# A change to a kernel

A Trainium2 kernel in Tile for eight cores. Each change is traced through the code before it is run; then its result is given, and at the end why.

## The inputs

From the reference program:

~~~python
D_MODEL = 1024
BATCH = 1
SEQ = 512
DEPTH = 1
EPS = 1e-6
CONV_WIDTH = D_MODEL
CONV_K = 3
GDN_HEADS = 8
GDN_DK = 128
GDN_DV = 128
GDN_CONV_K = 4
GDN_CHUNK = 64
GDN_QK = GDN_HEADS * GDN_DK
GDN_VW = GDN_HEADS * GDN_DV
D_FF = 256 * ((8 * D_MODEL // 3 + 255) // 256)
FFN_CONV_K = 3
IN_SPLITS = (CONV_WIDTH, CONV_WIDTH, CONV_WIDTH, GDN_QK, GDN_QK, GDN_VW, GDN_VW, GDN_HEADS, GDN_HEADS, D_MODEL, D_MODEL)
IN_WIDTH = sum(IN_SPLITS)
kernel_name = "hybrid_shortconv_gdn_gated_merge_convffn"
_drawn_inputs = setup_float32
def setup_float32(seed: int = 0) -> dict:
    key = jax.random.key(0)
    ks = jax.random.split(key, 16)
    f32 = jnp.float32
    nrm = lambda k, shape, scale: jax.random.normal(k, shape, f32) * scale
    x = jax.random.normal(ks[0], (BATCH, SEQ, D_MODEL), f32)
    norm_mix_g = 1.0 + nrm(ks[1], (DEPTH, D_MODEL), 0.02)
    w_in = nrm(ks[2], (DEPTH, D_MODEL, IN_WIDTH), D_MODEL ** -0.5)
    conv_a_w = nrm(ks[3], (DEPTH, CONV_K, CONV_WIDTH), CONV_K ** -0.5)
    gdn_conv_w = nrm(ks[4], (DEPTH, GDN_CONV_K, 2 * GDN_QK + GDN_VW), GDN_CONV_K ** -0.5)
    gdn_A_log = jnp.log(jax.random.uniform(ks[5], (DEPTH, GDN_HEADS), f32, 1.0, 16.0))
    dt = jnp.exp(jax.random.uniform(ks[6], (DEPTH, GDN_HEADS), f32, np.log(1e-3), np.log(1e-1)))
    gdn_dt_bias = dt + jnp.log(-jnp.expm1(-dt))
    gdn_norm_g = 1.0 + nrm(ks[7], (DEPTH, GDN_DV), 0.02)
    w_a_out = nrm(ks[8], (DEPTH, CONV_WIDTH, D_MODEL), CONV_WIDTH ** -0.5)
    w_b_out = nrm(ks[9], (DEPTH, GDN_VW, D_MODEL), GDN_VW ** -0.5)
    w_o = nrm(ks[10], (DEPTH, D_MODEL, D_MODEL), D_MODEL ** -0.5)
    norm_ffn_g = 1.0 + nrm(ks[11], (DEPTH, D_MODEL), 0.02)
    w_up = nrm(ks[12], (DEPTH, D_MODEL, 2 * D_FF), D_MODEL ** -0.5)
    ffn_conv_w = nrm(ks[13], (DEPTH, FFN_CONV_K, 2 * D_FF), FFN_CONV_K ** -0.5)
    w_down = nrm(ks[14], (DEPTH, D_FF, D_MODEL), D_FF ** -0.5)
    norm_final_g = 1.0 + nrm(ks[15], (D_MODEL,), 0.02)
    return {"x": x, "norm_mix_g": norm_mix_g, "w_in": w_in, "conv_a_w": conv_a_w,
            "gdn_conv_w": gdn_conv_w, "gdn_A_log": gdn_A_log, "gdn_dt_bias": gdn_dt_bias,
            "gdn_norm_g": gdn_norm_g, "w_a_out": w_a_out, "w_b_out": w_b_out, "w_o": w_o,
            "norm_ffn_g": norm_ffn_g, "w_up": w_up, "ffn_conv_w": ffn_conv_w, "w_down": w_down,
            "norm_final_g": norm_final_g}
def setup_float32(seed=0):
    import zlib
    import numpy as np
    out = dict(_drawn_inputs(seed))
    spreads = {}
    factors = {'gdn_norm_g': 8.0, 'norm_ffn_g': 4.185, 'norm_final_g': 2.856}
    for name, (base, spread) in spreads.items():
        noise = np.random.default_rng([zlib.crc32(name.encode()), seed]).standard_normal(out[name].shape)
        drawn = base * np.exp(spread * noise) if base else spread * noise
        out[name] = __import__('jax').numpy.asarray(drawn.astype(out[name].dtype))
    for name, factor in factors.items():
        out[name] = (out[name] * factor).astype(out[name].dtype)
    return out
def setup_inputs():
    return {k: jnp.asarray(v).astype(jnp.bfloat16) for k, v in setup_float32(0).items()}
~~~

## The kernel

This version passes the check below.

~~~python
import concourse.tile as tile
import concourse.bass as bass
from concourse import mybir
from concourse.libnrt import PhysicalAddress
from concourse.replica_groups import get_dma_mask_from_physical, logical_to_physical_core_id
BF = mybir.dt.bfloat16
F32 = mybir.dt.float32
AF = mybir.ActivationFunctionType
OP = mybir.AluOpType
GROUPS = [list(range(8))]
EPS = 1e-6
FF = 352
FT = ((0, 128), (128, 128), (256, 96))
def input_shard_spec():
    return {}
def kernel(tc, ins, outs):
    nc = tc.nc
    with tc.manual_schedule():
        _body(tc, nc, ins, outs)
def _body(tc, nc, ins, outs):
    V, S, P, T, Q = nc.vector, nc.scalar, nc.gpsimd, nc.tensor, nc.sync
    mm = T.matmul
    with tc.sbuf_pool(name="sb", bufs=1) as sb, tc.psum_pool(name="ps", bufs=8) as pp:
        def st(name, shape, dt=BF):
            return sb.tile(shape, dt, name=name)
        def t2k(name, shape, dt=F32):
            return sb.tile(shape, dt, name=name, tag="t2k", bufs=13)
        def t1k(name, shape, dt=BF):
            return sb.tile(shape, dt, name=name, tag="t1k", bufs=30)
        def bank(name, dt=F32):
            return pp.tile([128, 512 if dt == F32 else 1024], dt, name=name, tag="ps")
        def after(dma, dep):
            tc.add_manual_dep(dma.ins, dep.ins.name, mybir.DependencyInfo(mybir.DependencyClass.Sync, mybir.DependencyReason.DATA), reason="pace")
        blk = lambda t, b: t[:, b * 128:(b + 1) * 128]
        f4 = lambda t: t[:].rearrange("p b s -> p (b s)")
        v8 = lambda t: t.rearrange("p (s f) -> p s f", f=64)
        def bc(m):
            return m.unsqueeze(1).to_broadcast([128, 4, 128])
        S.preload_act_table_set("natural_log_exp_and_others")
        x = ins["x"]
        xs = sb.tile([128, 4, 1024], BF, name="xs", tag="big8")
        for b in range(4):
            Q.dma_start(out=xs[:, b, :], in_=x[0, b * 128:(b + 1) * 128, :])
        prm0 = st("prm0", [8, 128])
        prm1 = st("prm1", [8, 128])
        prm2 = st("prm2", [16, 128])
        S.dma_start(out=prm0[:], in_=ins["norm_mix_g"][0].rearrange("(k p) -> k p", p=128))
        S.dma_start(out=prm1[:], in_=ins["norm_ffn_g"][0].rearrange("(k p) -> k p", p=128))
        S.dma_start(out=prm2[15:16, :], in_=ins["gdn_norm_g"][0:1, :])
        warm = t1k("warm", [128, 512])
        V.memset(warm[:], 0.0)
        ident = st("ident", [128, 128])
        P.memset(ident[:], 1.0)
        P.affine_select(ident[:], ident[:], [[-1, 128]], OP.is_equal, 0.0, base=0, channel_multiplier=1)
        onesb = st("onesb", [128, 128])
        V.memset(onesb[:], 1.0)
        epst = st("epst", [128, 1], F32)
        V.memset(epst[:], EPS)
        nhalf = st("nhalf", [128, 4], F32)
        V.memset(nhalf[:], -0.5)
        pads = {}
        for n in ("kp", "qp", "vp"):
            pads[n] = st(n, [128, 515])
            V.memset(pads[n][:, 0:3], 0.0)
        up_ = st("up_", [128, 514])
        V.memset(up_[:, 0:2], 0.0)
        pads["up_"] = up_
        pid = Q.partition_id()
        w_in = ins["w_in"][0].rearrange("(k p) c -> p k c", p=128)
        def load_w(name, col):
            t = t2k(name, [128, 8, 128], BF)
            Q.dma_start(out=t[:], in_=w_in[:, :, bass.ds(pid * 128 + col, 128)])
            return t
        wk = load_w("wk", 4096)
        wab = st("wab", [128, 8, 16])
        Q.dma_start(out=wab[:], in_=w_in[:, :, 7168:7184])
        wq = load_w("wq", 3072)
        wv = load_w("wv", 5120)
        wz = load_w("wz", 6144)
        wcg = load_w("wcg", 1024)
        wxv = load_w("wxv", 2048)
        wbg = load_w("wbg", 0)
        wg = st("wg", [128, 8, 256])
        Q.dma_start(out=wg[:], in_=w_in[:, :, bass.ds(pid * 256 + 7184, 256)])
        pidp = P.partition_id()
        prm3 = st("prm3", [6, FF])
        gcw = ins["gdn_conv_w"][0].rearrange("t (g c) -> t g c", c=1024)
        P.dma_start(out=prm2[0:12, :], in_=gcw[:, :, bass.ds(pidp * 128, 128)])
        P.dma_start(out=prm2[12:15, :], in_=ins["conv_a_w"][0][:, bass.ds(pidp * 128, 128)])
        alog = st("alog", [128, 1])
        dtb = st("dtb", [128, 1])
        P.dma_start(out=dtb[:], in_=ins["gdn_dt_bias"][0, bass.ds(pidp, 1)].partition_broadcast(128))
        P.dma_start(out=alog[:], in_=ins["gdn_A_log"][0, bass.ds(pidp, 1)].partition_broadcast(128))
        every = st("every", [128, 8, 512])
        def mask(name, inside, outside, *conds):
            t = st(name, [128, 128])
            P.memset(t[:], inside)
            for size, base, up in conds:
                sg = 1 if up else -1
                P.affine_select(t[:], t[:], [[-sg * size, 128 // size], [0, size]] if size > 1 else [[-sg, 128]], OP.is_ge, outside, base=-sg * base, channel_multiplier=sg)
            return t[:]
        tri = mask("tri", 1.0, 0.0, (1, 0, False))
        posm = mask("posm", 0.0, 1e30, (1, 1, True))
        negm = mask("negm", 0.0, -1e30, (1, 0, False))
        m1 = mask("m1", 1.0, 0.0, (2, 1, False), (1, 1, True))
        xrow = st("xrow", [128, 1, 1024])
        def load_sq(name, key):
            ts = []
            src = ins[key][0].rearrange("(k p) c -> p k c", p=128)
            for h in range(4):
                t = sb.tile([128, 2, 1024], BF, name=f"{name}{h}", tag="wbig", bufs=15)
                Q.dma_start(out=t[:], in_=src[:, 2 * h:2 * h + 2, :])
                ts += [t[:, 0, :], t[:, 1, :]]
            return ts
        wa = load_sq("wa", "w_a_out")
        wb = load_sq("wb", "w_b_out")
        wo = load_sq("wo", "w_o")
        wu = st("wu", [128, 8, 2 * FF])
        gfin = st("gfin", [128, 256])
        def load_wu(i, h, dep):
            wup = ins["w_up"][0].rearrange("(k p) c -> p k c", p=128)
            after(Q.dma_start(out=wu[:, 4 * h:4 * h + 4, i * FF:(i + 1) * FF], in_=wup[:, 4 * h:4 * h + 4, bass.ds(pid * FF + i * 2816, FF)]), dep)
        wd = {}
        wdn = ins["w_down"][0].rearrange("(r f) c -> f r c", f=FF)
        wd_list = [(t, h, a) for t in range(3) for h in range(4) for a in range(2)]
        wd_tile = {}
        def load_wd(cnt, dep=None, pair=True):
            while cnt > 0:
                t, h, a = wd_list.pop(0)
                o, n = FT[t]
                if a == 0:
                    wd_tile[t, h] = sb.tile([128, 2, 1024], BF, name=f"wd{t}_{h}", tag="wbig", bufs=15)
                w_ = wd_tile[t, h]
                e_ = a + 1
                if a == 0 and pair and cnt >= 2:
                    wd_list.pop(0)
                    e_ = 2
                d = Q.dma_start(out=w_[0:n, a:e_], in_=wdn[o:o + n, 2 * h + a:2 * h + e_, :])
                if dep is not None:
                    after(d, dep)
                for c in range(a, e_):
                    wd[t, 2 * h + c] = w_[0:n, c, :]
                cnt -= e_ - a
        load_wd(3)
        pw = bank("pw")
        def warm_pe(n):
            for _ in range(n):
                mm(pw[:], warm[:, 0:128], warm[:], start=True, stop=True)
        warm_pe(4)
        prmT0 = st("prmT0", [128, 8], F32)
        xT = sb.tile([128, 4, 8, 128], BF, name="xT", tag="bigx")
        ss = st("ss", [128, 4], F32)
        r = st("r", [128, 4], F32)
        rhi = st("rhi", [128, 4])
        rlo = st("rlo", [128, 4])
        junk = st("junk", [128, 1024])
        prmT2 = st("prmT2", [128, 16], F32)
        dg = st("dg", [128, 12, 128])
        KT, QT, VT, CT = (1, 4, 7, 10), (0, 3, 6, 9), (2, 5, 8, 11), (12, 13, 14)
        junk3 = st("junk3", [128, 1024])
        V.scalar_tensor_tensor(junk3[:], xs[:, 0, :], 1.0 / 1024, xs[:, 0, :], OP.mult, OP.mult, accum_out=ss[:, 0:1])
        for b in range(1, 4):
            S.activation(junk[:], xs[:, b, :], AF.Square, scale=1.0 / 32, accum_out=ss[:, b:b + 1])
        S.activation(r[:], ss[:], AF.Ln, bias=epst[:])
        S.activation(r[:], r[:], AF.Exp, scale=-0.5)
        eA = st("eA", [128, 1], F32)
        S.activation(eA[:], alog[:], AF.Exp)
        for b in range(4):
            pth = []
            for hf in range(2):
                if b >= 2 or hf == 0:
                    pt = bank(f"ptx{b}{hf}", BF)
                pth.append(pt)
                for k in range(4 * hf, 4 * hf + 4):
                    T.transpose(pt[:, k * 128:(k + 1) * 128], xs[:, b, k * 128:(k + 1) * 128], ident[:])
            if b == 0:
                p0 = bank("pt0", BF)
                T.transpose(p0[:, 0:8], prm0[:], ident[0:8, 0:8])
                V.tensor_copy(prmT0[:], p0[:, 0:8])
            for hf in range(2):
                k0 = 4 * hf
                if b == 3 and hf == 0:
                    V.tensor_copy(rhi[:], r[:])
                    V.tensor_tensor(rlo[:], r[:], rhi[:], OP.subtract)
                if b == 3 and hf == 1:
                    for k in range(4, 8):
                        S.mul(xT[:, b, k, :], pth[1][:, k * 128:(k + 1) * 128], prmT0[:, k:k + 1])
                else:
                    V.tensor_tensor(xT[:, b, k0:k0 + 4, :], pth[hf][:, k0 * 128:(k0 + 4) * 128].rearrange("p (k s) -> p k s", s=128), prmT0[:, k0:k0 + 4].unsqueeze(2).to_broadcast([128, 4, 128]), OP.mult)
            if b == 1:
                p2 = bank("pt2", BF)
                T.transpose(p2[:, 0:16], prm2[0:16, :], ident[0:16, 0:16])
                V.tensor_copy(prmT2[:], p2[:, 0:16])
        for a in KT:
            P.tensor_scalar(dg[:, a, :], ident[:], prmT2[:, a:a + 1], None, OP.mult)
        I4 = t1k("I4", [128, 4, 128])
        P.tensor_copy(I4[:], bc(ident[:]))
        m2 = mask("m2", 1.0, 0.0, (8, 7, False), (2, 2, True))
        m8 = mask("m8", 1.0, 0.0, (32, 31, False), (8, 8, True))
        m32 = mask("m32", 1.0, 0.0, (32, 32, True))
        pk = bank("pk")
        pab = bank("pab")
        pabv = pab[:, 0:64].rearrange("p (b c) -> p b c", c=16)
        prb = bank("prb")
        for b in range(4):
            if b == 3:
                for n in range(4):
                    mm(blk(prb, n), rhi[:, n:n + 1].to_broadcast([128, 128]), ident[:], start=True, stop=False)
                    mm(blk(prb, n), rlo[:, n:n + 1].to_broadcast([128, 128]), ident[:], start=False, stop=True)
            def k_mm():
                for k in range(8):
                    mm(blk(pk, b), wk[:, k, :], xT[:, b, k, :], start=(k == 0), stop=(k == 7))
            if b < 3:
                k_mm()
            for k in range(8):
                mm(pabv[:, b, :], xT[:, b, k, :], wab[:, k, :], start=(k == 0), stop=(k == 7))
            if b == 3:
                k_mm()
        rbc = st("rbc", [128, 512], F32)
        S.copy(rbc[:], prb[:])
        def scaled(dst, ps):
            V.tensor_tensor(pads[dst][:, 3:], ps[:], rbc[:], OP.mult)
        dtf = st("dtf", [128, 1], F32)
        V.tensor_copy(dtf[:], dtb[:])
        pidv = V.partition_id()
        ab = st("ab", [128, 2, 4], F32)
        for h in range(2):
            V.tensor_tensor(ab[:, h, :].unsqueeze(2), pabv[:, :, bass.ds(pidv + 8 * h, 1)], r[:].unsqueeze(2), OP.mult)
        za = st("za", [128, 4], F32)
        V.tensor_scalar(za[:], ab[:, 0, :], dtf[:], None, OP.add)
        scaled("kp", pk)
        aba = st("aba", [128, 4], F32)
        ea = st("ea", [128, 4], F32)
        la = st("la", [128, 4], F32)
        eb = st("eb", [128, 4], F32)
        S.activation(aba[:], za[:], AF.Abs)
        S.activation(ea[:], aba[:], AF.Exp, scale=-1.0)
        S.activation(eb[:], ab[:, 1, :], AF.Exp, scale=-1.0)
        S.activation(la[:], ea[:], AF.Ln, bias=1.0)
        S.preload_act_table_set("exp_and_others")
        for a in VT:
            V.tensor_scalar(dg[:, a, :], ident[:], prmT2[:, a:a + 1], None, OP.mult)
        sp = st("sp", [128, 4], F32)
        V.scalar_tensor_tensor(sp[:], za[:], 0.0, la[:], OP.max, OP.add)
        g = st("g", [128, 4], F32)
        V.tensor_scalar(g[:], sp[:], eA[:], -1.0, OP.mult, OP.mult)
        ghi = st("ghi", [128, 4])
        glo = st("glo", [128, 4])
        V.tensor_copy(ghi[:], g[:])
        V.tensor_tensor(glo[:], g[:], ghi[:], OP.subtract)
        beta = st("beta", [128, 4], F32)
        V.tensor_scalar(eb[:], eb[:], 1.0, None, OP.add)
        V.reciprocal(beta[:], eb[:])
        r2 = t2k("r2", [128, 512])
        P.tensor_tensor(r2[:], rbc[:], rbc[:], OP.mult)
        P.tensor_copy(xrow[:], xs[:, bass.ds(pidp // 2, 1), :])
        rcv = st("rcv", [128, 8, 64])
        rcg = st("rcg", [128, 8, 2, 64])
        orc = st("orc", [128, 8, 64])
        rb2 = st("rb2", [128, 8, 64])
        arc = [st(f"ar{t}", [128, 8, 64]) for t in range(3)]
        hT = sb.tile([128, 8, 8, 64], BF, name="hT", tag="big8")
        shared = [rcv[:], rcg[:], orc[:], hT[:], rb2[:]] + [a[:] for a in arc] + [every[:]]
        with tc.collective(replica_groups=GROUPS, shared_outs=shared, sems=16) as cc:
            _main(locals())
class _NS:
    pass
def _main(env):
    e = _NS()
    e.__dict__.update(env)
    tc, nc, cc, bank, st, t1k, t2k, mm, blk, v8, f4, bc, load_wd = e.tc, e.nc, e.cc, e.bank, e.st, e.t1k, e.t2k, e.mm, e.blk, e.v8, e.f4, e.bc, e.load_wd
    V, S, P, T, Q = nc.vector, nc.scalar, nc.gpsimd, nc.tensor, nc.sync
    ident, onesb, rbc, r, r2, pads, dg, xT = e.ident, e.onesb, e.rbc, e.r, e.r2, e.pads, e.dg, e.xT
    rcv, rcg, orc, hT, rb2, arc, every = e.rcv, e.rcg, e.orc, e.hT, e.rb2, e.arc, e.every
    sems = list(cc.sems)
    def exchange(out, in_, **kw):
        s = sems.pop(0)
        inc = cc.remote_dma_broadcast_einops(out, in_, remote_sem=s, **kw)
        cc.wait_inc(s, inc, acquire=[out])
    A2A = "R p S f -> S p R f"
    box = {}
    def lazy(name, dt=F32):
        def f():
            if name not in box:
                box[name] = bank(name, dt)
            return box[name]
        return f
    pend = []
    def flush():
        while pend:
            pend.pop(0)()
    def proj_units(w, c0, psn, done):
        def u(k):
            def f():
                mm(lazy(psn)()[:], w[:, k, c0:c0 + 128], xT[:, :, k, :], start=(k == 0), stop=(k == 7))
                if k == 7:
                    pend.append(done)
            return f
        return [u(k) for k in range(8)]
    qT = st("qT", [128, 512])
    qsq = t1k("qsq", [128, 512])
    qd = st("qd", [128, 512])
    vs = st("vs", [128, 4, 128])
    vb = st("vb", [128, 4, 128])
    zs = st("zs", [128, 4, 128])
    e2 = st("e2", [128, 4], F32)
    AT = st("AT", [128, 4, 128])
    kT = st("kT", [128, 512])
    DT = st("DT", [128, 4, 128])
    eGbc = st("eGbc", [128, 512])
    kbg = st("kbg", [128, 4, 128])
    kdec = st("kdec", [128, 4, 128])
    rkb = st("rkb", [128, 4], F32)
    kgs = st("kgs", [128, 4], F32)
    eG = st("eG", [128, 12], F32)
    pay = st("pay", [128, 8, 64])
    payg = st("payg", [128, 8, 2, 64])
    cg2 = t2k("cg2", [128, 512])
    bgt = t1k("bgt", [128, 512])
    prmT1 = st("prmT1", [128, 8], F32)
    prmT1h = st("prmT1h", [128, 8], F32)
    ident2 = st("ident2", [128, 64])
    sel4 = st("sel4", [4, 128])
    gf4 = st("gf4", [4, 256])
    prmT3 = st("prmT3", [128, 18], F32)
    cqs = [t1k(f"cq{j}", [128, 512]) for j in range(4)]
    def q_tap(j):
        def f():
            S.mul(cqs[j][:], pads["qp"][:, j:j + 512], e.prmT2[:, 3 * j:3 * j + 1])
            if j in (1, 3):
                P.tensor_tensor(cqs[j][:], cqs[j][:], cqs[j - 1][:], OP.add)
            if j == 3:
                P.tensor_tensor(cqs[3][:], cqs[3][:], cqs[1][:], OP.add)
        return f
    def q_silu():
        S.activation(qT[:], cqs[3][:], AF.Silu)
        P.tensor_tensor(qd[:], qT[:], eGbc[:], OP.mult)
    def qsq_op():
        V.tensor_tensor(qsq[:], qT[:], qT[:], OP.mult)
    def vs_op():
        S.activation(f4(vs), box["cv"][:], AF.Silu)
        for n in range(4):
            P.tensor_scalar(vb[:, n, :], vs[:, n, :], rkb[:, n:n + 1], None, OP.mult)
    def zs_op():
        for n in range(4):
            S.activation(zs[:, n, :], blk(box["pz"], n), AF.Silu, scale=r[:, n:n + 1])
    def v_unit(b):
        def f():
            for j, a in enumerate(e.VT):
                mm(blk(lazy("cv")(), b), pads["vp"][:, j + b * 128:j + b * 128 + 128], dg[:, a, :], start=(j == 0), stop=(j == 3))
        return f
    def z_unit(b, hf):
        def f():
            for k in range(4 * hf, 4 * hf + 4):
                mm(blk(lazy("pz")(), b), xT[:, b, k, :], e.wz[:, k, :], start=(k == 0), stop=(k == 7))
        return f
    def kn_unit():
        pkn = box["pkn"] = bank("pkn", BF)
        for b in range(4):
            T.transpose(blk(pkn, b), blk(kT, b), ident[:])
    def kn_kbg():
        for b in range(4):
            V.tensor_scalar(kbg[:, b, :], blk(box["pkn"], b), kgs[:, b:b + 1], None, OP.mult)
    def kn_kdec():
        for b in range(4):
            V.tensor_scalar(kdec[:, b, :], blk(box["pkn"], b), eG[:, 8 + b:9 + b], None, OP.mult)
    def qq_unit():
        psq = bank("psq")
        for b in range(4):
            mm(psq[:, b:b + 1], blk(qsq, b), onesb[:, 0:1], start=True, stop=True)
        V.tensor_scalar(e2[:], psq[:, 0:4], EPS, EPS * 128.0, OP.add, OP.mult)
    def kq_unit():
        pkq = bank("pkq")
        for b in range(4):
            mm(blk(pkq, b), blk(kT, b), blk(qT, b), start=True, stop=True)
        V.tensor_tensor(f4(AT), pkq[:], f4(DT), OP.mult)
    def cg_done():
        V.tensor_tensor(cg2[:], box["pcg"][:], r2[:], OP.mult)
    ca = [t1k(f"ca{j}", [128, 512]) for j in range(3)]
    def xv_done():
        V.tensor_tensor(e.up_[:, 2:], box["pxv"][:], cg2[:], OP.mult)
    def ca_mul(j):
        return lambda: S.mul(ca[j][:], e.up_[:, j:j + 512], e.prmT2[:, 12 + j:13 + j])
    def ca_add(j):
        V.tensor_tensor(ca[j][:], ca[j][:], ca[j - 1][:], OP.add)
    def bg_done():
        V.tensor_tensor(bgt[:], box["pbg"][:], rbc[:], OP.mult)
        box["pay"] = V.tensor_tensor(pay[:], v8(ca[2][:]), v8(bgt[:]), OP.mult)
    def g_done(i):
        def f():
            gx = t2k(f"gx{i}", [128, 512])
            V.tensor_tensor(gx[:], box[f"pg{i}"][:], rbc[:], OP.mult)
            box["th"] = S.activation(payg[:, :, i, :], v8(gx[:]), AF.Tanh, scale=0.5)
        return f
    def send_gates():
        exchange(rcg[:].rearrange("p r a f -> p r (a f)"), payg[:].rearrange("p s a f -> p s (a f)"), rearrange=A2A)
        e.load_wu(0, 1, box["th"])
        e.load_wu(1, 0, box["th"])
        e.load_wu(1, 1, box["th"])
        load_wd(1)
    def misc_unit():
        pt = bank("pt3", BF)
        for j in range(2):
            T.transpose(pt[:, 6 * j:6 * j + 6], blk(e.prm3, j), ident[0:6, 0:6])
        T.transpose(pt[:, 64:72], e.prm1[:], ident[0:8, 0:8])
        pf = bank("pt4")
        for h in range(2):
            i = 3 * (1 - h)
            mm(pf[h * 64:h * 64 + 64, 0:3], e.prm3[:, 256:320], ident[0:6, i:i + 3], start=True, stop=True, tile_position=(0, h * 64))
        for h in range(4):
            i = 3 * (1 - h % 2)
            mm(pf[h * 32:h * 32 + 32, 3:6], e.prm3[:, 320:352], ident[0:6, i:i + 3], start=True, stop=True, tile_position=(0, h * 32))
        def done():
            V.tensor_copy(prmT3[:, 0:12], pt[:, 0:12])
            V.tensor_copy(prmT3[:, 12:18], pf[:, 0:6])
            V.tensor_copy(prmT1[:], pt[:, 64:72])
            P.tensor_scalar(prmT1h[:], prmT1[:], 0.5, None, OP.mult)
            P.memset(every[:], 0.0)
        pend.append(done)
    first = []
    def mix_mm(ps, w, rhs, ms, ks, start, stop):
        for m in ms:
            for k in ks:
                i = mm(ps[:, (m % 4) * 64:(m % 4 + 1) * 64], w[k][:, m * 128:(m + 1) * 128], rhs(k), start=(start and k == ks[0] and m == ms[0]), stop=(stop and k == ks[-1] and m == ms[-1]))
                first.append(i)
    K8 = list(range(8))
    v42 = lambda t: t.rearrange("p (r t f) -> p r t f", t=2, f=64)
    t1 = t2k("t1", [128, 512])
    def ya_unit(h, j):
        def f():
            ps = lazy(f"pya{h}")()
            m = 4 * h + j
            for k in K8:
                mm(ps[:, j * 64:(j + 1) * 64], e.wa[k][:, m * 128:(m + 1) * 128], rcv[:, k, :], start=(k == 0), stop=(k == 7))
            if j == 3:
                box[f"ya{h}"] = ps
        return f
    def fl(f):
        def g():
            flush()
            f()
        return g
    units = []
    units += proj_units(e.wq, 0, "pq", lambda: e.scaled("qp", box["pq"]))
    units += proj_units(e.wv, 0, "pv", lambda: e.scaled("vp", box["pv"]))
    units += proj_units(e.wcg, 0, "pcg", cg_done)
    units += [kn_unit]
    units += [v_unit(b) for b in range(4)]
    units += proj_units(e.wxv, 0, "pxv", xv_done)
    units += [z_unit(b, h) for b in range(4) for h in range(2)]
    units += proj_units(e.wbg, 0, "pbg", bg_done)
    units += proj_units(e.wg, 0, "pg0", g_done(0))
    units += proj_units(e.wg, 128, "pg1", g_done(1))
    units += [misc_unit]
    units += [ya_unit(h, j) for h in range(2) for j in range(4)]
    units = units[::-1]
    def fill(n):
        while n > 0 and units:
            units.pop()()
            n -= 1
    fill(4)
    pck = bank("pck")
    for j, a in enumerate(e.KT):
        mm(pck[:], dg[:, a, :], pads["kp"][:, j:j + 512], start=(j == 0), stop=(j == 3))
    thk = t1k("thk", [128, 512])
    S.activation(thk[:], pck[:], AF.Tanh, scale=0.5)
    V.scalar_tensor_tensor(kT[:], thk[:], 1.0, pck[:], OP.add, OP.mult)
    fill(2)
    ghi, glo = e.ghi, e.glo
    pG = bank("pG")
    for i, gg in enumerate((ghi, glo)):
        mm(pG[:, 0:4], e.tri, gg[:], start=(i == 0), stop=(i == 1))
    for i, gg in enumerate((ghi, glo)):
        mm(pG[:, 4:8], onesb[:], gg[:], start=(i == 0), stop=(i == 1))
    pGb = bank("pGb")
    for b in range(4):
        for i, gg in enumerate((ghi, glo)):
            mm(blk(pGb, b), gg[:, b:b + 1].to_broadcast([128, 128]), e.tri, start=(i == 0), stop=(i == 1))
    G = st("G", [128, 8], F32)
    V.tensor_copy(G[:], pG[:, 0:8])
    dd = t2k("dd", [128, 4, 128])
    dt_ = t2k("dt_", [128, 4, 128])
    pGbv = pGb[:].rearrange("p (b s) -> p b s", b=4)
    gd = st("gd", [128, 4], F32)
    ksq = t1k("ksq", [128, 512])
    for b in range(4):
        V.scalar_tensor_tensor(dd[:, b, :], pGbv[:, b, :], G[:, b:b + 1], e.posm, OP.subtract, OP.max)
        if b == 1:
            V.tensor_tensor(ksq[:], kT[:], kT[:], OP.mult)
    V.tensor_tensor(gd[:], G[:, 4:8], G[:, 0:4], OP.subtract)
    D = t1k("D", [128, 4, 128])
    S.activation(D[:], dd[:], AF.Exp, scale=-1.0)
    S.activation(eGbc[:], pGb[:], AF.Exp)
    S.activation(eG[:, 0:8], G[:], AF.Exp)
    S.activation(eG[:, 8:12], gd[:], AF.Exp)
    fill(3)
    pkk = bank("pkk")
    for b in range(4):
        mm(blk(pkk, b), blk(kT, b), blk(kT, b), start=True, stop=True)
    fill(2)
    pss = bank("pss")
    for b in range(4):
        mm(pss[:, b:b + 1], ksq[:, b * 128:(b + 1) * 128], onesb[:, 0:1], start=True, stop=True)
    sse = st("sse", [128, 4], F32)
    V.tensor_scalar(sse[:], pss[:, 0:4], 4.0 * EPS, None, OP.add)
    rk2 = st("rk2", [128, 4], F32)
    V.reciprocal(rk2[:], sse[:])
    rk = st("rk", [128, 4], F32)
    cneg = st("cneg", [128, 4], F32)
    V.scalar_tensor_tensor(cneg[:], rk2[:], -1.0, e.beta[:], OP.mult, OP.mult)
    L = t1k("L", [128, 4, 128])
    for b in range(4):
        V.scalar_tensor_tensor(L[:, b, :], blk(pkk, b), cneg[:, b:b + 1], D[:, b, :], OP.mult, OP.mult)
    Lf = [t1k(f"Lf{a}", [128, 4, 128]) for a in range(4)]
    V.tensor_tensor(Lf[0][:], L[:], bc(e.m1), OP.mult)
    P.tensor_tensor(rk[:], sse[:], e.nhalf[:], OP.pow)
    P.tensor_tensor(Lf[2][:], L[:], bc(e.m8), OP.mult)
    P.tensor_tensor(Lf[3][:], L[:], bc(e.m32), OP.mult)
    flush()
    fill(9)
    I4 = e.I4
    pV = bank("pV")
    mm(pV[:], ident[:], f4(I4), start=True, stop=False)
    for b in range(4):
        mm(blk(pV, b), Lf[0][:, b, :], ident[:], start=False, stop=(b == 3))
    Vm = t1k("Vm0", [128, 4, 128])
    S.copy(f4(Vm), pV[:])
    V.tensor_tensor(Lf[1][:], L[:], bc(e.m2), OP.mult)
    Tm = t1k("Tm0", [128, 4, 128])
    V.tensor_tensor(Tm[:], Lf[0][:], I4[:], OP.add)
    flush()
    def small():
        V.scalar_tensor_tensor(kgs[:], cneg[:], -1.0, eG[:, 0:4], OP.mult, OP.mult)
        V.tensor_tensor(rkb[:], rk[:], e.beta[:], OP.mult)
    def dt_part(b0):
        def f():
            for b in (b0, b0 + 1):
                V.scalar_tensor_tensor(dt_[:, b, :], pGbv[:, b, :], G[:, b:b + 1], e.negm, OP.subtract, OP.min)
        return f
    def dt_exp():
        S.activation(DT[:], dt_[:], AF.Exp)
        S.preload_act_table_set("silu_and_others")
    def prm_dma():
        P.tensor_scalar(ident2[:], ident[:, bass.ds((e.pidp % 2) * 64, 64)], 2.0, None, OP.mult)
        P.memset(sel4[:], 1.0)
        P.affine_select(sel4[:], sel4[:], [[1, 128]], OP.is_ge, 0.0, base=0, channel_multiplier=-32)
        P.affine_select(sel4[:], sel4[:], [[-1, 128]], OP.is_ge, 0.0, base=31, channel_multiplier=32)
        P.dma_start(out=gf4[:], in_=e.ins["norm_final_g"].rearrange("(h c) -> h c", h=4))
        fcw = e.ins["ffn_conv_w"][0]
        for i in range(2):
            P.dma_start(out=e.prm3[3 * i:3 * i + 3, :], in_=fcw[:, bass.ds(e.pidp * FF + i * 2816, FF)])
    side_v = {"K0": [small, dt_part(0)], "Y0": [dt_part(2)], "V1": [], "K1": [kn_kbg], "Y1": [kn_kdec], "V2": [], "K2": [flush], "Y2": [qsq_op], "V3": []}
    side_s = {"V0": [q_tap(0)], "N0": [q_tap(1)], "Z0": [dt_exp], "T0": [], "N1": [q_tap(2)], "Z1": [q_tap(3)], "T1": [vs_op], "N2": [q_silu], "Z2": [ca_mul(0), ca_mul(1), ca_mul(2)]}
    def side(key):
        for t in (side_s, side_v):
            for f in t.get(key, ()):
                f()
    side("V0")
    for rd in range(3):
        Lo = Lf[rd + 1]
        fill(4 if rd == 1 else 3)
        pK = bank(f"pK{rd}")
        pN = bank(f"pN{rd}")
        for b in range(4):
            mm(blk(pK, b), Lo[:, b, :], Vm[:, b, :], start=True, stop=True)
        for b in range(4):
            mm(blk(pN, b), Vm[:, b, :], Lo[:, b, :], start=True, stop=True)
        K_ = t1k(f"K{rd}", [128, 4, 128])
        N_ = t1k(f"N{rd}", [128, 4, 128])
        V.tensor_copy(f4(K_), pK[:])
        side(f"K{rd}")
        S.copy(f4(N_), pN[:])
        side(f"N{rd}")
        fill(3)
        pY = bank(f"pY{rd}")
        pZ = bank(f"pZ{rd}")
        mm(pZ[:], ident[:], f4(I4), start=True, stop=False)
        for b in range(4):
            mm(blk(pY, b), K_[:, b, :], Tm[:, b, :], start=True, stop=True)
        for b in range(4):
            mm(blk(pZ, b), N_[:, b, :], K_[:, b, :], start=False, stop=(b == 3))
        Y_ = t1k(f"Y{rd}", [128, 4, 128])
        Z_ = t1k(f"Z{rd}", [128, 4, 128])
        V.tensor_tensor(f4(Y_), pY[:], f4(Tm), OP.add)
        side(f"Y{rd}")
        S.copy(f4(Z_), pZ[:])
        side(f"Z{rd}")
        fill(3)
        pV = bank(f"pVn{rd}")
        for b in range(4):
            mm(blk(pV, b), Y_[:, b, :], Z_[:, b, :], start=True, stop=True)
        Vm = t1k(f"Vm{rd + 1}", [128, 4, 128])
        V.tensor_copy(f4(Vm), pV[:])
        if rd < 2:
            pT = bank(f"pTn{rd}")
            for b in range(4):
                mm(blk(pT, b), Z_[:, b, :], Y_[:, b, :], start=True, stop=True)
            Tm = t1k(f"Tm{rd + 1}", [128, 4, 128])
            S.copy(f4(Tm), pT[:])
            side(f"T{rd}")
        flush()
        if rd == 0:
            prm_dma()
    qq_unit()
    kq_unit()
    fill(2)
    pW = bank("pW")
    for b in range(4):
        mm(blk(pW, b), Vm[:, b, :], kbg[:, b, :], start=True, stop=True)
    pU = bank("pU")
    for b in range(4):
        mm(blk(pU, b), Vm[:, b, :], vb[:, b, :], start=True, stop=True)
    W_ = t1k("W_", [128, 4, 128])
    S.copy(f4(W_), pW[:])
    zs_op()
    U_ = t1k("U_", [128, 4, 128])
    V.tensor_copy(f4(U_), pU[:])
    fill(3)
    pS = bank("pS0")
    mm(pS[:, 0:128], kdec[:, 0, :], U_[:, 0, :], start=True, stop=True)
    pM = bank("pM")
    for n in (1, 2):
        mm(blk(pM, n), W_[:, n, :], kdec[:, n, :], start=True, stop=True)
    pR = bank("pR")
    for b in range(4):
        mm(blk(pR, b), W_[:, b, :], AT[:, b, :], start=True, stop=True)
    Sst = [None, t1k("S1", [128, 128])]
    V.tensor_copy(Sst[1][:], pS[:, 0:128])
    MT = t1k("MT", [128, 4, 128])
    for n in (1, 2):
        V.scalar_tensor_tensor(MT[:, n, :], ident[:], eG[:, 4 + n:5 + n], blk(pM, n), OP.mult, OP.subtract)
    RT = t1k("RT", [128, 512])
    V.tensor_tensor(RT[:], qd[:], pR[:], OP.subtract)
    ca_add(1)
    oT = t1k("oT", [128, 512])
    of = t1k("of", [128, 4, 128])
    so = st("so", [128, 4], F32)
    fo = st("fo", [128, 4], F32)
    junk2 = st("junk2", [128, 128])
    def o_block(b):
        pO = bank(f"pO{b}")
        mm(pO[:, 0:128], AT[:, b, :], U_[:, b, :], start=True, stop=(b == 0))
        if b > 0:
            mm(pO[:, 0:128], blk(RT, b), Sst[b][:], start=False, stop=True)
        S.activation(junk2[:], pO[:, 0:128], AF.Square, scale=128.0 ** -0.5, accum_out=so[:, b:b + 1])
        P.tensor_tensor(fo[:, b:b + 1], so[:, b:b + 1], e2[:, b:b + 1], OP.add)
        P.tensor_tensor(fo[:, b:b + 1], fo[:, b:b + 1], e.nhalf[:, 0:1], OP.pow)
        return pO
    def o_fin(b, pO):
        V.scalar_tensor_tensor(of[:, b, :], pO[:, 0:128], fo[:, b:b + 1], zs[:, b, :], OP.mult, OP.mult)
    fill(1)
    prev = o_block(0)
    for n in (1, 2):
        fill(2)
        pS = bank(f"pS{n}")
        mm(pS[:, 0:128], kdec[:, n, :], U_[:, n, :], start=True, stop=False)
        mm(pS[:, 0:128], MT[:, n, :], Sst[n][:], start=False, stop=True)
        s_ = t1k(f"S{n + 1}", [128, 128])
        V.tensor_copy(s_[:], pS[:, 0:128])
        Sst.append(s_)
        o_fin(n - 1, prev)
        if n == 1:
            ca_add(2)
        if n == 2:
            flush()
        fill(2)
        prev = o_block(n)
    fill(1)
    nxt = o_block(3)
    exchange(rcv[:], pay[:], rearrange=A2A)
    e.load_wu(0, 0, box["pay"])
    o_fin(2, prev)
    poT = bank("poT", BF)
    fill(5)
    flush()
    for b in range(3):
        T.transpose(blk(poT, b), of[:, b, :], ident[:])
    o_fin(3, nxt)
    fill(1)
    flush()
    T.transpose(blk(poT, 3), of[:, 3, :], ident[:])
    oc = V.tensor_scalar(oT[:], poT[:, 0:512], e.prmT2[:, 15:16], None, OP.mult)
    exchange(orc[:], v8(oT[:]), rearrange=A2A)
    load_wd(1, oc)
    send_gates()
    fill(1)
    flush()
    fill(1000)
    pend.clear()
    wu = e.wu
    t2 = t2k("t2", [128, 512])
    mix = t1k("mix", [128, 8, 64])
    mixf = mix[:].rearrange("p k f -> p (k f)")
    for h in range(2):
        c = slice(h * 256, h * 256 + 256)
        pyb = bank(f"pyb{h}")
        mix_mm(pyb, e.wb, lambda k: orc[:, k, :], range(4 * h, 4 * h + 4), K8, True, True)
        V.scalar_tensor_tensor(v42(t1[:, c]), rcg[:, 2 * h:2 * h + 2], 1.0, v42(box[f"ya{h}"][:, 0:256]), OP.add, OP.mult)
        V.scalar_tensor_tensor(v42(t2[:, c]), rcg[:, 4 + 2 * h:6 + 2 * h], 1.0, v42(pyb[:, 0:256]), OP.add, OP.mult)
        V.tensor_tensor(mixf[:, c], t2[:, c], t1[:, c], OP.add)
    po = [bank(f"po{h}") for h in range(4)]
    for h in range(4):
        for k in (2 * h, 2 * h + 1):
            mm(po[h][:, (k % 4) * 64:(k % 4 + 1) * 64], e.xrow[:, 0, k * 128:(k + 1) * 128], ident2[:], start=(k == 2 * h), stop=False)
    for h in range(4):
        mix_mm(po[h], e.wo, lambda k: mix[:, k, :], range(2 * h, 2 * h + 2), K8[0:4], False, False)
    x1b = st("x1b", [128, 8, 64])
    hx = t1k("hx", [128, 8, 64])
    sq1 = t1k("sq1", [128, 8, 64])
    S.preload_act_table_set("natural_log_exp_and_others")
    def send_k(a, b):
        exchange(hT[:, a:b], hx[:, a:b], repeat="R p k f -> S p k R f")
    for h in range(4):
        mix_mm(po[h], e.wo, lambda k: mix[:, k, :], range(2 * h, 2 * h + 2), K8[4:8], False, True)
        k2 = slice(2 * h, 2 * h + 2)
        src = po[h][:, (h % 2) * 128:(h % 2) * 128 + 128].rearrange("p (k f) -> p k f", f=64)
        V.tensor_tensor(hx[:, k2], src, prmT1h[:, k2].unsqueeze(2).to_broadcast([128, 2, 64]), OP.mult)
        if h == 0:
            send_k(0, 1)
            send_k(1, 2)
        elif h < 3:
            send_k(2 * h, 2 * h + 2)
        S.activation(sq1[:, k2], src, AF.Square, scale=0.5 / 32)
    for h in range(4):
        k2 = slice(2 * h, 2 * h + 2)
        V.tensor_scalar(x1b[:, k2], po[h][:, (h % 2) * 128:(h % 2) * 128 + 128].rearrange("p (k f) -> p k f", f=64), 0.5, None, OP.mult)
    pw = bank("pw2")
    def warm_pe(n):
        for _ in range(n):
            mm(pw[:], e.junk[:, 0:128], e.junk[:, 0:512], start=True, stop=True)
    pgf = bank("pgf")
    mm(pgf[:, 0:256], sel4[:], gf4[:], start=True, stop=True)
    warm_pe(2)
    pn = bank("pn")
    for k in range(8):
        mm(pn[:, 0:64], onesb[:], sq1[:, k, :], start=(k == 0), stop=(k == 7))
    rn = st("rn", [128, 64], F32)
    rnb = st("rnb", [128, 64])
    S.activation(rn[:], pn[:, 0:64], AF.Ln, bias=e.epst[:])
    xi = S.activation(rnb[:], rn[:], AF.Exp, scale=-0.5)
    exchange(rb2[:], rnb[:], repeat="R p f -> S p R f")
    send_k(6, 8)
    S.copy(e.gfin[:], pgf[:, 0:256])
    S.preload_act_table_set("silu_and_others")
    load_wd(11, xi)
    rb2f = rb2[:].rearrange("p r f -> p (r f)")
    hv = lambda k: hT[:, k].rearrange("p r f -> p (r f)")
    cw = lambda i, t, j: prmT3[:, 6 * t + 3 * i + j:6 * t + 3 * i + j + 1]
    cwA = lambda j: prmT3[:, 12 + j:13 + j]
    cwB = lambda j: prmT3[:, 15 + j:16 + j]
    def up_mm(ps, i, t, ks, src):
        o, n = FT[t]
        for k in ks:
            mm(ps[0:n, :], wu[:, k, i * FF + o:i * FF + o + n], src(k), start=(k == 0), stop=(k == 7))
    XT = [(i, t) for t in range(2) for i in range(2)]
    Y0, Y1, Y2, SG, E_ = {}, {}, {}, {}, {}
    def raw_scale(q):
        i, t = XT[q]
        n = FT[t][1]
        E_[q] = t1k(f"e{i}{t}", [128, 512])
        V.tensor_tensor(E_[q][0:n, :], pu[q][0:n, :], rb2f[0:n, :], OP.mult)
        Y0[q] = t1k(f"y0_{q}", [128, 512])
        Y1[q] = t1k(f"y1_{q}", [128, 512])
        Y2[q] = t1k(f"y2_{q}", [128, 512])
        P.tensor_scalar(Y2[q][0:n, 2:], E_[q][0:n, 0:510], cw(i, t, 0)[0:n], None, OP.mult)
    def raw_y0(q):
        i, t = XT[q]
        n = FT[t][1]
        S.mul(Y0[q][0:n, :], E_[q][0:n, :], cw(i, t, 2)[0:n])
    def raw_y1(q):
        i, t = XT[q]
        n = FT[t][1]
        S.mul(Y1[q][0:n, 1:], E_[q][0:n, 0:511], cw(i, t, 1)[0:n])
    def raw_join(q):
        i, t = XT[q]
        n = FT[t][1]
        y = Y0[q]
        V.tensor_tensor(y[0:n, 2:], y[0:n, 2:], Y2[q][0:n, 2:], OP.add)
        V.tensor_tensor(y[0:n, 1:], y[0:n, 1:], Y1[q][0:n, 1:], OP.add)
    def taps0(q):
        i, t = XT[q]
        n = FT[t][1]
        Y0[q] = t1k(f"y0_{q}", [128, 512])
        S.mul(Y0[q][0:n, :], pu[q][0:n, :], cw(i, t, 2)[0:n])
    def taps12(q):
        i, t = XT[q]
        n = FT[t][1]
        y = Y0[q]
        V.scalar_tensor_tensor(y[0:n, 1:], pu[q][0:n, 0:511], cw(i, t, 1)[0:n], y[0:n, 1:], OP.mult, OP.add)
        V.scalar_tensor_tensor(y[0:n, 2:], pu[q][0:n, 0:510], cw(i, t, 0)[0:n], y[0:n, 2:], OP.mult, OP.add)
    def gate(t):
        n = FT[t][1]
        SG[t] = t1k(f"sg{t}", [128, 512])
        S.activation(SG[t][0:n, :], Y0[2 * t][0:n, :], AF.Silu)
    def act_out(t):
        n = FT[t][1]
        ac = t1k(f"ac{t}", [128, 512])
        op = V.tensor_tensor(ac[0:n, :], SG[t][0:n, :], Y0[2 * t + 1][0:n, :], OP.mult)
        exchange(arc[t][0:n], v8(ac[0:n, :]), rearrange=A2A)
        return op
    combf = st("combf", [128, 4, 32], F32)
    P.memset(combf[:], 0.0)
    for a in range(4):
        P.affine_select(combf[:], combf[:], [[0, 4], [-1, 32]], OP.not_equal, 1.0, base=-32 * a, channel_multiplier=1)
    zero2 = st("zero2", [128, 2])
    P.memset(zero2[:], 0.0)
    hTs = e.sb.tile([128, 8, 8, 64], BF, name="hTs", tag="bigx")
    hvs = lambda k: hTs[:, k].rearrange("p r f -> p (r f)")
    def pre(eng, k):
        eng.tensor_tensor(hvs(k), hv(k), rb2f, OP.mult)
    pu = {}
    pu[0], pu[1] = bank("pu0"), bank("pu1")
    pd = [bank("pdA"), bank("pdB")]
    for a in range(4):
        for i in range(2):
            if a > 0:
                up_mm(pu[i], i, 0, K8[2 * a:2 * a + 2], hv)
        if a == 0:
            for k in range(2):
                for i in range(2):
                    up_mm(pu[i], i, 0, [k], hv)
            for c in range(2):
                for j in range(2):
                    for h in range(4):
                        mm(pd[c][h * 32:h * 32 + 32, j * 128:j * 128 + 128], x1b[:, 2 * h + j, c * 32:c * 32 + 32], ident[:], start=(j == 0), stop=False, tile_position=(0, h * 32))
    for k in (6, 7):
        pre(P, k)
    for k in range(4):
        pre(V, k)
    raw_scale(0)
    for k in (4, 5):
        pre(V, k)
    raw_scale(1)
    for q in range(2, 4):
        pu[q] = bank(f"pu{q}")
        up_mm(pu[q], XT[q][0], XT[q][1], K8, hvs)
    puA, puB = bank("puA"), bank("puB")
    for k in range(8):
        for h in range(2):
            c0 = (1 - h) * FF + 256
            mm(puA[h * 64:h * 64 + 64, :], wu[:, k, c0:c0 + 64], hvs(k), start=(k == 0), stop=(k == 7), tile_position=(0, h * 64))
    for h in range(2):
        mm(puB[h * 32:h * 32 + 32, 0:2], ident[:, 0:32], zero2[:], start=True, stop=True, tile_position=(0, h * 32))
    for k in range(8):
        for h in range(4):
            c0 = (1 - h % 2) * FF + 320
            rhs = hvs(k)[:, 0:256] if h < 2 else hvs(k)[:, 254:512]
            mm(puB[h * 32:h * 32 + 32, 2:258] if h < 2 else puB[h * 32:h * 32 + 32, 0:258], wu[:, k, c0:c0 + 32], rhs, start=(k == 0), stop=(k == 7), tile_position=(0, h * 32))
    raw_y0(0)
    raw_y1(0)
    raw_y0(1)
    taps0(2)
    raw_y1(1)
    raw_join(0)
    gate(0)
    taps12(2)
    raw_join(1)
    load_wd(4, act_out(0))
    taps0(3)
    gate(1)
    taps12(3)
    load_wd(4, act_out(1))
    YA, SGA = t1k("YA", [128, 512]), t1k("SGA", [128, 512])
    YB, SGB = t1k("YB", [128, 256]), t1k("SGB", [128, 256])
    ac2 = t1k("ac2", [128, 512])
    S.mul(YA[:], puA[:], cwA(2))
    V.scalar_tensor_tensor(YA[:, 1:], puA[:, 0:511], cwA(1), YA[:, 1:], OP.mult, OP.add)
    V.scalar_tensor_tensor(YA[:, 2:], puA[:, 0:510], cwA(0), YA[:, 2:], OP.mult, OP.add)
    S.mul(YB[:], puB[:, 2:258], cwB(2))
    S.activation(SGA[0:64, :], YA[64:128, :], AF.Silu)
    V.scalar_tensor_tensor(YB[:], puB[:, 1:257], cwB(1), YB[:], OP.mult, OP.add)
    V.scalar_tensor_tensor(YB[:], puB[:, 0:256], cwB(0), YB[:], OP.mult, OP.add)
    S.activation(SGB[0:32, :], YB[32:64, :], AF.Silu)
    S.activation(SGB[64:96, :], YB[96:128, :], AF.Silu)
    V.tensor_tensor(ac2[0:64, :], SGA[0:64, :], YA[0:64, :], OP.mult)
    V.tensor_tensor(ac2[64:96, 0:256], SGB[0:32, :], YB[0:32, :], OP.mult)
    V.tensor_tensor(ac2[64:96, 256:512], SGB[64:96, :], YB[64:96, :], OP.mult)
    exchange(arc[2][0:96], v8(ac2[0:96, :]), rearrange=A2A)
    S.preload_act_table_set("natural_log_exp_and_others")
    def down(t, R, c):
        o, n = FT[t]
        for h in range(4):
            mm(pd[c][h * 32:h * 32 + 32, 0:256], arc[t][0:n, R, c * 32:c * 32 + 32], e.wd[t, R][:, h * 256:h * 256 + 256], start=False, stop=(t == 2 and R == 7), tile_position=(0, h * 32))
    for t in range(2):
        for R in range(8):
            for c in range(2):
                down(t, R, c)
    sf = st("sf", [128, 2], F32)
    rf = st("rf", [128, 2], F32)
    xg = t2k("xg", [128, 512])
    fin = t1k("fin", [128, 512])
    def sumsq(c):
        S.activation(e.junk[:, 0:256], pd[c][:, 0:256], AF.Square, scale=1.0 / 32, accum_out=sf[:, c:c + 1])
        V.tensor_tensor(xg[:, c * 256:c * 256 + 256], pd[c][:, 0:256], e.gfin[:], OP.mult)
    def norm(c):
        cs = slice(c * 256, c * 256 + 256)
        psf = bank(f"psf{c}")
        mm(psf[:, 0:1], combf[:].rearrange("p a b -> p (a b)"), sf[:, c:c + 1], start=True, stop=True)
        S.activation(rf[:, c:c + 1], psf[:, 0:1], AF.Ln, bias=e.epst[:])
        S.activation(rf[:, c:c + 1], rf[:, c:c + 1], AF.Exp, scale=-0.5)
        V.tensor_scalar(fin[:, cs], xg[:, cs], rf[:, c:c + 1], None, OP.mult)
    for R in range(8):
        down(2, R, 0)
    sumsq(0)
    for R in range(5):
        down(2, R, 1)
    norm(0)
    for R in range(5, 8):
        down(2, R, 1)
    sumsq(1)
    norm(1)
    pieces = [(slice(h * 64, h * 64 + 64), slice(c * 256, c * 256 + 256)) for c in range(2) for h in range(2)]
    fs = [sems.pop(0) for _ in pieces]
    for arm in tc.SwitchCoreId([mybir.EngineType.Pool]):
        rank = arm.logical % 8
        phys0 = logical_to_physical_core_id(arm.logical - rank, arm.node_id_4, trn_type="TRN2")
        own = logical_to_physical_core_id(arm.logical, arm.node_id_4, trn_type="TRN2")
        pa = PhysicalAddress.from_phys(phys0, node_id=arm.node_id_4)
        for f, (ps_, cs_) in zip(fs, pieces):
            cc.remote_dma(every[ps_, rank, cs_], fin[ps_, cs_], remote_sem=f, pid=pa.pnc, routing_id=pa.rid, dma_engine_mask=get_dma_mask_from_physical(own, phys0))
        if rank == 0:
            tot = 0
            for q in range(8):
                pq = logical_to_physical_core_id(arm.logical + q, arm.node_id_4, trn_type="TRN2")
                tot += bin(get_dma_mask_from_physical(pq, phys0)).count("1")
            for f, (ps_, cs_) in zip(fs, pieces):
                cc.wait_inc(f, tot, acquire=[every[ps_, :, cs_]])
    ov = e.outs[0][0].rearrange("(r c s) (h f) -> c h s r f", c=2, s=32, h=4)
    for a in range(8):
        c, h = divmod(a, 4)
        (Q if a % 2 == 0 else S).dma_start(out=ov[c][h], in_=every[h * 32:h * 32 + 32, :, c * 256:c * 256 + 256])
~~~

## The check

Each version is built for the chip and then run in the instruction-level simulator with its race detector on. The run must end, and the outputs must be finite and agree with the reference within bounds. A version can fail by a data race, a semaphore race, a deadlock, NaN or inf, wrong values, a read of memory that it has not written, or a refusal by the build. The simulator fills memory that was never written with NaN and refuses most reads of bytes that still belong to an earlier tile. Tile gives a tile its slot at its first write; tiles of one tag take their slots in the order in which the code first writes them, while other ready work may be reordered; a deadlock over slots is found when the kernel is built.

## Change 1, to the kernel above

~~~diff
--- before.py
+++ after.py
@@ -42,11 +42,9 @@
         for b in range(4):
             Q.dma_start(out=xs[:, b, :], in_=x[0, b * 128:(b + 1) * 128, :])
         prm0 = st("prm0", [8, 128])
-        prm1 = st("prm1", [8, 128])
-        prm2 = st("prm2", [16, 128])
+        prm1 = st("prm1", [9, 128])
         S.dma_start(out=prm0[:], in_=ins["norm_mix_g"][0].rearrange("(k p) -> k p", p=128))
-        S.dma_start(out=prm1[:], in_=ins["norm_ffn_g"][0].rearrange("(k p) -> k p", p=128))
-        S.dma_start(out=prm2[15:16, :], in_=ins["gdn_norm_g"][0:1, :])
+        S.dma_start(out=prm1[0:8, :], in_=ins["norm_ffn_g"][0].rearrange("(k p) -> k p", p=128))
         warm = t1k("warm", [128, 512])
         V.memset(warm[:], 0.0)
         ident = st("ident", [128, 128])
@@ -76,6 +74,7 @@
         Q.dma_start(out=wab[:], in_=w_in[:, :, 7168:7184])
         wq = load_w("wq", 3072)
         wv = load_w("wv", 5120)
+        Q.dma_start(out=prm1[8:9, :], in_=ins["gdn_norm_g"][0:1, :])
         wz = load_w("wz", 6144)
         wcg = load_w("wcg", 1024)
         wxv = load_w("wxv", 2048)
@@ -83,6 +82,7 @@
         wg = st("wg", [128, 8, 256])
         Q.dma_start(out=wg[:], in_=w_in[:, :, bass.ds(pid * 256 + 7184, 256)])
         pidp = P.partition_id()
+        prm2 = st("prm2", [15, 128])
         prm3 = st("prm3", [6, FF])
         gcw = ins["gdn_conv_w"][0].rearrange("t (g c) -> t g c", c=1024)
         P.dma_start(out=prm2[0:12, :], in_=gcw[:, :, bass.ds(pidp * 128, 128)])
@@ -154,7 +154,7 @@
         rhi = st("rhi", [128, 4])
         rlo = st("rlo", [128, 4])
         junk = st("junk", [128, 1024])
-        prmT2 = st("prmT2", [128, 16], F32)
+        prmT2 = st("prmT2", [128, 15], F32)
         dg = st("dg", [128, 12, 128])
         KT, QT, VT, CT = (1, 4, 7, 10), (0, 3, 6, 9), (2, 5, 8, 11), (12, 13, 14)
         junk3 = st("junk3", [128, 1024])
@@ -189,8 +189,8 @@
                     V.tensor_tensor(xT[:, b, k0:k0 + 4, :], pth[hf][:, k0 * 128:(k0 + 4) * 128].rearrange("p (k s) -> p k s", s=128), prmT0[:, k0:k0 + 4].unsqueeze(2).to_broadcast([128, 4, 128]), OP.mult)
             if b == 1:
                 p2 = bank("pt2", BF)
-                T.transpose(p2[:, 0:16], prm2[0:16, :], ident[0:16, 0:16])
-                V.tensor_copy(prmT2[:], p2[:, 0:16])
+                T.transpose(p2[:, 0:15], prm2[:], ident[0:15, 0:15])
+                V.tensor_copy(prmT2[:], p2[:, 0:15])
         for a in KT:
             P.tensor_scalar(dg[:, a, :], ident[:], prmT2[:, a:a + 1], None, OP.mult)
         I4 = t1k("I4", [128, 4, 128])
@@ -317,7 +317,7 @@
     payg = st("payg", [128, 8, 2, 64])
     cg2 = t2k("cg2", [128, 512])
     bgt = t1k("bgt", [128, 512])
-    prmT1 = st("prmT1", [128, 8], F32)
+    prmT1 = st("prmT1", [128, 9], F32)
     prmT1h = st("prmT1h", [128, 8], F32)
     ident2 = st("ident2", [128, 64])
     sel4 = st("sel4", [4, 128])
@@ -400,21 +400,10 @@
         load_wd(1)
     def misc_unit():
         pt = bank("pt3", BF)
-        for j in range(2):
-            T.transpose(pt[:, 6 * j:6 * j + 6], blk(e.prm3, j), ident[0:6, 0:6])
-        T.transpose(pt[:, 64:72], e.prm1[:], ident[0:8, 0:8])
-        pf = bank("pt4")
-        for h in range(2):
-            i = 3 * (1 - h)
-            mm(pf[h * 64:h * 64 + 64, 0:3], e.prm3[:, 256:320], ident[0:6, i:i + 3], start=True, stop=True, tile_position=(0, h * 64))
-        for h in range(4):
-            i = 3 * (1 - h % 2)
-            mm(pf[h * 32:h * 32 + 32, 3:6], e.prm3[:, 320:352], ident[0:6, i:i + 3], start=True, stop=True, tile_position=(0, h * 32))
+        T.transpose(pt[:, 0:9], e.prm1[:], ident[0:9, 0:9])
         def done():
-            V.tensor_copy(prmT3[:, 0:12], pt[:, 0:12])
-            V.tensor_copy(prmT3[:, 12:18], pf[:, 0:6])
-            V.tensor_copy(prmT1[:], pt[:, 64:72])
-            P.tensor_scalar(prmT1h[:], prmT1[:], 0.5, None, OP.mult)
+            V.tensor_copy(prmT1[:], pt[:, 0:9])
+            P.tensor_scalar(prmT1h[:], prmT1[:, 0:8], 0.5, None, OP.mult)
             P.memset(every[:], 0.0)
         pend.append(done)
     first = []
@@ -450,8 +439,8 @@
     units += [z_unit(b, h) for b in range(4) for h in range(2)]
     units += proj_units(e.wbg, 0, "pbg", bg_done)
     units += proj_units(e.wg, 0, "pg0", g_done(0))
+    units += [misc_unit]
     units += proj_units(e.wg, 128, "pg1", g_done(1))
-    units += [misc_unit]
     units += [ya_unit(h, j) for h in range(2) for j in range(4)]
     units = units[::-1]
     def fill(n):
@@ -671,7 +660,7 @@
     e.load_wu(0, 0, box["pay"])
     o_fin(2, prev)
     poT = bank("poT", BF)
-    fill(5)
+    fill(6)
     flush()
     for b in range(3):
         T.transpose(blk(poT, b), of[:, b, :], ident[:])
@@ -679,7 +668,7 @@
     fill(1)
     flush()
     T.transpose(blk(poT, 3), of[:, 3, :], ident[:])
-    oc = V.tensor_scalar(oT[:], poT[:, 0:512], e.prmT2[:, 15:16], None, OP.mult)
+    oc = V.tensor_scalar(oT[:], poT[:, 0:512], prmT1[:, 8:9], None, OP.mult)
     exchange(orc[:], v8(oT[:]), rearrange=A2A)
     load_wd(1, oc)
     send_gates()
@@ -730,7 +719,17 @@
             mm(pw[:], e.junk[:, 0:128], e.junk[:, 0:512], start=True, stop=True)
     pgf = bank("pgf")
     mm(pgf[:, 0:256], sel4[:], gf4[:], start=True, stop=True)
-    warm_pe(2)
+    pf = bank("pt4")
+    for j in range(2):
+        mm(pf[:, 6 * j:6 * j + 6], blk(e.prm3, j), ident[0:6, 0:6], start=True, stop=True)
+    for h in range(2):
+        i = 3 * (1 - h)
+        mm(pf[h * 64:h * 64 + 64, 12:15], e.prm3[:, 256:320], ident[0:6, i:i + 3], start=True, stop=True, tile_position=(0, h * 64))
+    for h in range(4):
+        i = 3 * (1 - h % 2)
+        mm(pf[h * 32:h * 32 + 32, 15:18], e.prm3[:, 320:352], ident[0:6, i:i + 3], start=True, stop=True, tile_position=(0, h * 32))
+    warm_pe(1)
+    V.tensor_copy(prmT3[:], pf[:, 0:18])
     pn = bank("pn")
     for k in range(8):
         mm(pn[:, 0:64], onesb[:], sq1[:, k, :], start=(k == 0), stop=(k == 7))
~~~

### Trace

1. Hunks in order.
 - `prm1` grows to 9 rows. The `prm2` allocation and its row 15 load leave this place.
 - A queue-Q DMA fills `prm1[8:9]` after `wv`.
 - `prm2` becomes [15,128], allocated after `pidp`.
 - `prmT2` becomes [128,15]. Its transpose and copy use 15 columns.
 - `prmT1` becomes [128,9].
 - `misc_unit` keeps one 9-column transpose into `pt3`. The `prm3` work and bank `pt4` leave it.
 - `misc_unit` moves ahead of the `pg1` units.
 - `fill(5)` becomes `fill(6)`.
 - `oc` scales by `prmT1[:, 8:9]`.
 - `pt4` reappears before `pn` with 8 matmuls and one copy to `prmT3`. One warm matmul is dropped.

2. Rows of `prm1` and `prm2`. Is any row read unwritten? `prm1[0:8, :]` is loaded on the S queue and `prm1[8:9, :]` on Q from `gdn_norm_g[0:1, :]`, so rows 0..8 are covered by disjoint writes. `prm2[0:12, :]` takes 4 taps × 3 groups and `prm2[12:15, :]` takes the 3 taps of `conv_a_w`; that makes 15 rows, all that `prm2[:]` reads. Tile gives the transposes their waits on these tracked tiles.

3. Odd transpose widths. `T.transpose(p2[:, 0:15], prm2[:], ident[0:15, 0:15])` writes 15 bf16 elements per partition, and `pt[:, 0:9]` writes 9. The Trainium skill's PSUM page says that a 2-byte transpose writes pairs as one 4-byte word and that an odd count zeroes the half-word after the last element. Both outputs start at column 0, so pairs (0,1)..(12,13) are aligned, and element 14 gets a zero partner in column 15. For `pt3` the zero lands in column 9. The copies read `p2[:, 0:15]` and `pt[:, 0:9]` only, and nothing else is packed into either bank. The stray zero is harmless and lies inside the bank.

4. Old readers of the removed column. `prmT2` is read at 3j+…, at VT columns up to 11, at KT up to 10, and at `12 + j` up to 14. The only reader of column 15 was `oc`, which now reads `prmT1[:, 8:9]`, an F32 [128,1] scalar: legal for `V.tensor_scalar`. `prmT1h` reads `prmT1[:, 0:8]`, which keeps the 8-column shape that the `hx` multiply needs.

5. Is `prmT1` written before `oc` in program order? Unit totals: pq 8, pv 16, pcg 24, kn 25, v 29, xv 37, z 45, bg 53, pg0 61, misc 62, pg1 70, ya 78.
 Fills: 4, 6, 9, 11, then `fill(9)` 20. Round 0 takes 3+3+3 → 29; round 1 takes 4+3+3 → 39; round 2 takes 9 → 48. Then 2 → 50, 3 → 53, 1 → 54. The scan at n=1 takes 4 → 58. At n=2 it goes to 60, flushes, and goes to 62. `fill(1)` → 63, `fill(6)` → 69, `fill(1)` → 70.
 So unit 62, `misc_unit`, runs in the last fill of n=2. Its `done` is pending until the `flush()` after `fill(6)`, which runs `g_done(0)` and then `done`. That comes before `oc`.

6. Is the second gate finished for `send_gates`? At 69 the `pg1` group has 7 of 8 matmuls; the later `fill(1)` reaches 70 and pends `g_done(1)`, and the next `flush()` runs it. Both halves of `payg` and `box["th"]` are therefore set before `send_gates()`. The increase from 5 to 6 exactly pays for the moved unit. With `fill(5)` kept, `pg1` would have stopped at 69. `box["pay"]` comes from unit 53, flushed at count 60, before the rcv exchange. The ya units start at 71, after `exchange(rcv[:], ...)`, so they read exchanged bytes.

7. PSUM slots, tag `ps`, 8 slots. Around the moved unit the live banks are `pg0` (held until the flush), `pt3`, `pO2`, `pg1`, `pO3`. `o_fin(2, prev)` ends `pO2` before `poT`, leaving `pg0`, `pt3`, `pg1`, `pO3`, `poT`: five. No slot has to wait for an instruction behind the waiting one on the PE queue.
 Later, the four `po` banks have their last reads in the `x1b` loop before `pgf` is first written. `pgf`, `pt4`, `pw2`, `pn` then make four. Their readers (`S.copy` to `gfin`, the `prmT3` copy, the `Ln`) all precede `pu2`, where the up phase needs many banks. With `pu0`, `pu1`, `pdA`, `pdB` they total eight even if all remained live, and in fact they are finished.

8. `prmT3` contents. `mm(pf[:, 6j:6j+6], blk(prm3, j), ident[0:6,0:6])` computes the block's transpose: K=6, M=128, N=6. Columns 0..11 are as before; `12:15` and `15:18` take the tiled groups that went to `prmT3[:, 12:15]` and `15:18`. `cw` indices 6t+3i+j and `cwA`, `cwB` still match. Each product is a single nonzero bf16 times 1.0 into fp32, so exact.
 Could a start flag spoil another group? The PSUM page says that start clears bits and not data, and every group here is one matmul on disjoint columns, with no later accumulation. All SBUF operands start at partition 0, so no two row tiles meet in this bank.

9. Timing of `prm3` and `prmT3`. `prm_dma()` loads `prm3` after round 0, long before the matmuls. `V.tensor_copy(prmT3[:], pf[:, 0:18])` precedes `raw_scale(0)`, the first reader of `cw`. No earlier unit reads `prmT3`. The copy needs only PE work already queued, so V cannot wait in a circle.

10. `P.memset(every[:], 0.0)` now runs one flush sooner, before the orc exchange. Does this weaken its order against the peers' final writes? Those writes follow the later exchanges, and the memset has moved earlier, so it still precedes them. The semaphore pops keep their order: rcv, orc, rcg, and so on.

11. Space: `prm2`, `prm1` and `prmT1` change by a few bytes of padded size. Pool tags t1k and t2k keep their first-write order, since `gx0` and `gx1` are written in the same sequence.

12. Weighing: no fault was found. The riskiest new access is `prmT1[:, 8:9]` in `oc`, closed by the `flush()` after `fill(6)`. Next comes the odd-width transpose, closed by copies that stop at columns 15 and 9. The forecast is that the version will pass.

Verdict before the run: it passes the check (chance of passing: 88 in 100).

### Result

The version passed the check.

## Why change 1 passed

A near version read memory that it had not written, or went out of bounds:

~~~text
concourse.bass_interp.WorkerFailure: Worker process crashed during simulation: 1 (exit code 1), 2 (exit code 1), 3 (exit code 1), 4 (exit code 1), 5 (exit code 1), 6 (exit code 1), 7 (exit code 1), 8 (exit code 1)
Worker 1 raised RuntimeError: Attempt to read data for sbuf tensor prmT1_453 (id: 110) accessed memory that's uninitialized
(The other workers' errors are in this exception's `raised`, and on stderr.)
~~~

From that version to this one:

~~~diff
--- before.py
+++ after.py
@@ -440,6 +440,6 @@
     units += proj_units(e.wbg, 0, "pbg", bg_done)
     units += proj_units(e.wg, 0, "pg0", g_done(0))
+    units += [misc_unit]
     units += proj_units(e.wg, 128, "pg1", g_done(1))
-    units += [misc_unit]
     units += [ya_unit(h, j) for h in range(2) for j in range(4)]
     units = units[::-1]
@@ -661,5 +661,5 @@
     o_fin(2, prev)
     poT = bank("poT", BF)
-    fill(5)
+    fill(6)
     flush()
     for b in range(3):
~~~

The fragile place is the new read in `oc`: `prmT1[:, 8:9]` is written only by `done`, which `misc_unit` appends to `pend`. That append must happen, and a `flush()` run it, before `oc` is traced. The rule comes from the code: `fill(n)` pops a fixed number of units, and `flush()` runs only what is already pending.

In this version `misc_unit` is unit 62. The fills reach 62 inside the loop at `n == 2`, then 63, then 69 after `fill(6)`. The following `flush()` writes `prmT1`. The last of `pg1`, unit 70, comes with the next `fill(1)`, and its `flush()` completes `payg` before `send_gates()`.

In the near version `misc_unit` stood after `pg1`, as unit 70. `fill(5)` gave 68 and `fill(1)` gave 69, so `oc` was traced first; only the `fill(1)` after `send_gates()` ran the unit. The message names that tensor: `prmT1_453` "accessed memory that's uninitialized". The starting kernel had the same order safely because `oc` read `prmT2[:, 15:16]`, written long before.

Moving the unit closes the read. `fill(6)` pays for it: with 5, `pg1` would stop one matmul short at `send_gates()`, so half of `payg` would be unwritten (not run).

On a chip. No chip run of this version is shown, and a pass in the simulator leaves that open.

The trace in hindsight. The forecast was right. Steps 5 and 6 decided it: `misc_unit` is unit 62, and 69 then 70 units are run before `oc` and `send_gates()`; both recounts agree. The result settles the doubt over `prmT1` being written in time.

Step 10, "now runs one flush sooner", is false: the memset ran in the third flush after `poT = bank(...)`, past `send_gates()`, and now runs in the first, two sooner.

Step 7, "leaving `pg0`, `pt3`, `pg1`, `pO3`, `poT`: five", is false: `flush()` issues the readers of `pg0` and `pt3` before the first write of `poT`, leaving three.

Step 8, "on disjoint columns", is false for the tiled matmuls: the two that write `12:15` share those columns, as do the four that write `15:18`; each set writes disjoint partitions, in different quadrants, so no group is spoiled.

Step 11, "change by a few bytes", is false for `prm1` and `prm2`: both keep 128 bf16 columns, so their bytes per partition are the same. Before padding, `prmT1` gains 4 bytes per partition and `prmT2`, which the step leaves out, loses 4.

No step leaned on a left-out line.

To carry over. When a value's last reader is pointed at a tile filled by a deferred unit, count the units run and flushed before that reader, and recount every later unit that the move displaces.
